# A change to a kernel

A Trainium2 kernel in raw Bass. Each change is traced through the code before it is run; then its result is given, and at the end why.

## The inputs

From the reference program:

~~~python
D_MODEL = 1024
BATCH = 1
SEQ = 256
DEPTH = 1
D_MIX = D_MODEL
D_ATT = D_MIX // 2
ATT_HEAD_DIM = 64
ATT_HEADS = D_ATT // ATT_HEAD_DIM
D_MLSTM = D_MIX - D_ATT
MLSTM_HEADS = 4
MLSTM_HEAD_DIM = D_MLSTM // MLSTM_HEADS
IN_WIDTH = 3 * D_ATT + 4 * D_MLSTM + 2 * MLSTM_HEADS
MOBA_BLOCK = 256
MOBA_TOPK = 3
MOBA_Q_CHUNK = 32
ROPE_THETA = 10000.0
MLSTM_CHUNK = 128
CONV_WIDTH = 4
N_GROUPS = 4
EXPERTS_PER_GROUP = 8
N_EXPERTS = N_GROUPS * EXPERTS_PER_GROUP
TOP_K_EXPERTS = 2
D_EXPERT = 512
MOE_BLOCK_ROWS = 256
NORM_EPS = 1e-6
NEG_INF = -1e30
DEPTH_2 = 2
N_MEM = 256
EPS = 1e-6
SEQ_WIDTH = 2 * D_MODEL
XA_HEADS = 4
XA_HEAD_DIM = D_MODEL // XA_HEADS
XA_WIDTH = XA_HEADS * XA_HEAD_DIM
MIX_WIDTH = SEQ_WIDTH + XA_WIDTH
GLA_HEADS = 4
GLA_DK = (D_MODEL // 2) // GLA_HEADS
GLA_DV = SEQ_WIDTH // GLA_HEADS
GLA_RANK = 16
GLA_TAU = 16.0
GLA_CHUNK = 64
S5_GROUP = 16
S5_GROUPS = SEQ_WIDTH // S5_GROUP
S5_STATE = 64
S5_CHUNK = 128
S5_DT_MIN = 1e-3
S5_DT_MAX = 1e-1
def setup_inputs(seed=0):
    out = dict(first_inputs(seed))
    for name, value in second_inputs(seed + 1).items():
        if name != "x":
            out[name + "_2"] = value
    return out
def setup_inputs(seed=0):
    import zlib
    import numpy as np
    out = dict(_drawn_inputs(seed))
    spreads = {}
    factors = {'norm1_g': 5.428,
     'conv_b': 8.0,
     'attn_out_g': 7.101,
     'mlstm_out_g': 8.0,
     'norm2_g': 3.912,
     'b_rg': 8.0,
     'b_re': 7.808,
     'norm_w_2': 3.109,
     'mem_norm_w_2': 8.0,
     'gla_gate_bias_2': 2.916,
     'gla_out_norm_w_2': 6.811,
     's5_lam_re_2': 200.0,
     's5_b_glu_2': 64.0,
     'final_norm_w_2': 22.489,
     's5_lam_im_2': 25.304,
     's5_log_step_2': 27.68,
     's5_b_re_2': 35.664,
     's5_b_im_2': 35.544,
     's5_c_re_2': 35.08,
     's5_c_im_2': 35.136}
    for name, (base, spread) in spreads.items():
        noise = np.random.default_rng([zlib.crc32(name.encode()), seed]).standard_normal(out[name].shape)
        drawn = base * np.exp(spread * noise) if base else spread * noise
        out[name] = jnp.asarray(drawn.astype(out[name].dtype))
    for name, factor in factors.items():
        out[name] = (out[name] * factor).astype(out[name].dtype)
    return out
~~~

## The kernel

This version passes the check below. Parts that the changes do not touch are left out, as marked.

~~~python
from contextlib import ExitStack
import numpy as np
import concourse.bass as bass
from concourse import mybir
F32 = mybir.dt.float32
F32R = mybir.dt.float32r
BF16 = mybir.dt.bfloat16
I32 = mybir.dt.int32
U32 = mybir.dt.uint32
ALU = mybir.AluOpType
ACT = mybir.ActivationFunctionType
AX = mybir.AxisListType.X
P = 128
# ... lines 14 to 20 left out
RING = 3
TILE = 4096
PI = 3.1415925
TWO_PI = 2.0 * np.pi
# ... lines 25 to 28 left out
FRONT = ("A0", "A2", "A1", "A3", "Q", "K", "V", "U0", "A4", "U1", "A5", "VM", "OM", "A6", "A7", "M0", "A8", "A9",
# ... lines 30 to 32 left out
T_END_FIRST = len(FRONT)
T_GLA = T_END_FIRST + 1
T_GLA_OUT = T_GLA + 14
T_S5 = T_GLA_OUT + 6
# ... lines 37 to 64 left out
class Core:
    def __init__(self, nc, ctx, dram):
        self.nc, self.ctx, self.dram = nc, ctx, dram
        self.ring = self.sb("ring", [P, RING, TILE])
# ... lines 69 to 71 left out
        self.hT = self.sb("hT", [P, KD, TOK])
# ... lines 73 to 79 left out
        self.landed = [self.sem(f"weights_landed_{j}") for j in range(RING)]
        self.tile_done = self.sem("tile_done")
        self.stage_sems = []
    def sb(self, name, shape, dt=F32, ctx=None):
        return (ctx or self.ctx).enter_context(self.nc.sbuf_tensor(name, shape, dt))
    def sem(self, name):
        if self.stage_sems is None:
            return self.ctx.enter_context(self.nc.semaphore(name))
        self.stage_sems.append(self.nc.alloc_semaphore(name))
        return self.stage_sems[-1]
# ... lines 90 to 113 left out
def bc(ap, axis, n):
    ap = ap.unsqueeze(axis)
    shape = list(ap.shape)
    shape[axis] = n
    return ap.broadcast_to(shape)
def stream(k, sp, used_from, used_to):
    n0, n1 = used_from + RING, min(used_to + RING, T_END)
    def load(n, j):
        sp.wait_ge(k.tile_done, n - (RING - 1))
        sp.dma_start(k.ring[:, j, :], k.dram["weights"][n]).then_inc(k.landed[j], 16)
    body = (n1 - n0) // RING
    if body > 1:
        with sp.Fori(0, body) as i:
            for j in range(RING):
                sp.wait_ge(k.tile_done, i * RING + (n0 + j - (RING - 1)))
                sp.dma_start(k.ring[:, (n0 + j) % RING, :],
                             k.dram["weights"][bass.ds(i * RING + (n0 + j), 1)].rearrange("a p n -> (a p) n")
                             ).then_inc(k.landed[(n0 + j) % RING], 16)
        n0 += body * RING
    for n in range(n0, n1):
        load(n, n % RING)
# ... lines 135 to 144 left out
def range_reduce(dve, r, n, ang):
    dve.tensor_scalar(n, ang, 1.0 / TWO_PI, ROUND, ALU.mult, ALU.add)
    dve.drain()
    dve.tensor_scalar(n, n, -ROUND, None, ALU.add)
    dve.drain()
    dve.scalar_tensor_tensor(out=r, in0=n, scalar=-TWO_PI_A, in1=ang, op0=ALU.mult, op1=ALU.add)
    dve.drain()
    dve.scalar_tensor_tensor(out=r, in0=n, scalar=-TWO_PI_B, in1=r, op0=ALU.mult, op1=ALU.add)
    dve.drain()
    dve.scalar_tensor_tensor(out=r, in0=n, scalar=-TWO_PI_C, in1=r, op0=ALU.mult, op1=ALU.add)
    dve.drain()
    return dve.tensor_scalar(r, r, PI, -PI, ALU.min, ALU.max)
def quarter_turn(dve, r, n, angle):
    dve.tensor_scalar(n, angle, PI / 2, -TWO_PI, ALU.is_gt, ALU.mult)
    dve.tensor_scalar(r, angle, float(np.pi / 2), None, ALU.add)
    dve.drain()
    dve.tensor_tensor(r, r, n, ALU.add)
    dve.drain()
    return dve.tensor_scalar(r, r, PI, -PI, ALU.min, ALU.max)
class TwoBanks:
# ... lines 165 to 182 left out
    def full(self, p):
        if self.tile(p) is not None:
            return self.k.tile_done, self.tile(p) + 1
# ... lines 186 to 218 left out
        last = pe.matmul(banks.bank(p)[:, f:f + 1], part[:, f * P:(f + 1) * P], k.c("quarters")[:, 0:1],
                         start=True, stop=True)
# ... lines 221 to 226 left out
def stage_mix(k, a):
    nc, d = k.nc, k.dram
    with ExitStack() as ctx:
        sb = lambda n, s, dt=F32: k.sb(n, s, dt, ctx=ctx)
# ... lines 231 to 245 left out
        ang, red, redc, turns = (r1[:, 1024 + 64 * i:1088 + 64 * i].rearrange("p (t n) -> p t n", t=TT) for i in range(4))
# ... lines 247 to 282 left out
        with nc.Block() as block:
            @block.sync
            def _(sp):
# ... lines 286 to 308 left out
            def _(pe):
# ... lines 310 to 460 left out
            def _(act):
# ... lines 462 to 550 left out
            def _(pool):
                pool.memset(q4[:], 0.0).then_inc(q4_zeroed, 1)
                pool.wait_ge(x_summed, TT)
                rsqrt_mean(k, pool, rstd_x[:], ss_x[:], D).then_inc(x_rstd_ready, 1)
                pool.wait_ge(mem_summed, TT)
                rsqrt_mean(k, pool, rstd_m[:], ss_m[:], D).then_inc(mem_rstd_ready, 1)
                for i, (heads, width) in enumerate(((slice(0, 8), 64), (slice(8, 12), 128))):
                    pool.wait_ge(squares, i + 1)
                    pool.tensor_scalar(hr[:, :, heads], hs[:, :, heads], 1.0 / width, EPS, ALU.mult, ALU.add)
                    pool.drain()
                    for t in range(TT):
                        last = pool.tensor_tensor(out=hr[:, t, heads], in0=hr[:, t, heads],
                                                  in1=k.c("minus_half")[:, heads], op=ALU.pow)
                    last.then_inc(rstd_ready, 1)
            @block.vector
            def _(dve):
# ... lines 567 to 809 left out
def load_expert(k, sp, a, e, j):
    for h in range(2):
        at = slice(h * TILE // 2, (h + 1) * TILE // 2)
        ring = a["ring2"] if e == 0 else k.ring
        sp.dma_start(ring[:, j, at], k.dram["experts"][3 * e + j][:, at]).then_inc(a["expert_landed"][e][j][h], 16)
def stage_route(k, a):
    with ExitStack() as ctx:
        sb = lambda name, s, dt=F32: k.sb(name, s, dt, ctx=ctx)
# ... lines 818 to 836 left out
        with k.nc.Block() as block:
            @block.sync
            def _(sp):
# ... lines 840 to 857 left out
            def _(pe):
# ... lines 859 to 900 left out
            def _(pool):
                pool.memset(a["y"][:], 0.0)
                pool.memset(a["selT"][:], 0.0)
                pool.drain()
                pool.sem_inc(zeroed, 1)
                pool.wait_ge(summed, TT)
                rsqrt_mean(k, pool, rstd[:], ss[:], D).then_inc(rstd_ready, 1)
            @block.scalar
            def _(act):
# ... lines 910 to 932 left out
            def _(dve):
# ... lines 934 to 1020 left out
def stage_experts(k, a):
    S2, HALF = 2 * SLOTS, TILE // 2
    with ExitStack() as ctx:
        sb = lambda name, s, dt=F32: k.sb(name, s, dt, ctx=ctx)
# ... lines 1025 to 1032 left out
        landed, rings = a["expert_landed"], (a["ring2"], k.ring)
# ... lines 1034 to 1042 left out
        with k.nc.Block() as block:
            @block.sync
            def _(sp):
                n_pass = passes(sp)
                def load(b, step, tile):
                    for j in range(3):
                        sp.wait_ge(done, step * 3 + (j + 1 + DONE0))
                        for h in range(2):
                            at = slice(h * HALF, (h + 1) * HALF)
                            sp.dma_start(rings[b][:, j, at], tile(j)[:, at]).then_inc(landed[b][j][h], 16)
# ... lines 1053 to 1065 left out
            def _(pe):
# ... lines 1067 to 1131 left out
            def _(act):
                n_pass = passes(act)
                with act.Fori(0, n_pass) as p:
                    with act.Fori(0, N_EXP // 2) as i:
                        for b in range(2):
                            s = p * N_EXP + i * 2 + b
                            act.wait_ge(done, s * 3 + (2 + DONE0))
                            act.activation(gate[:], h_ps[lower, :], ACT.Silu).then_inc(silu_done, 1)
                            act.wait_ge(selT_done, s + 2)
                            act.copy(selT[:, b, :], selT_ps).then_inc(selT_ready, 1)
                            act.wait_ge(act_turned, s + 1)
                            act.copy(act_t[:], actT_ps).then_inc(act_t_ready, 1)
                            act.wait_ge(done, s * 3 + (3 + DONE0))
                            act.copy(y[:], y_ps).then_inc(y_ready, 1)
            @block.vector
            def _(dve):
# ... lines 1148 to 1176 left out
def stage_first_end(k, a):
    with ExitStack() as ctx:
# ... lines 1179 to 1186 left out
        with k.nc.Block() as block:
            @block.vector
            def _(dve):
# ... lines 1190 to 1209 left out
            def _(act):
                for t in range(TT):
                    for i, (sem, src, junk) in enumerate(((x_ready, k.x, sq), (xg_ready, xg, sq_g))):
                        act.wait_ge(sem, t + 1)
                        act.activation(junk[:, t], src[:, t], ACT.Square, accum_out=ss[:, t, i:i + 1]).then_inc(summed, 1)
                for t in range(TT):
                    act.wait_ge(*((half_done, 1) if t == 0 else (k.tile_done, T_END_FIRST + 1)))
                    act.activation(a["vm"][:, t, 512:1024], k.ps[:, 6 + t, :], ACT.Copy).then_inc(vm_out, 1)
            @block.gpsimd
            def _(pool):
                for t in range(TT):
                    pool.wait_ge(summed, 2 * t + 1)
                    mean, tiny, both, turn_by, keep_by = (stat[:, t, i:i + 1] for i in range(5))
                    pool.tensor_scalar(mean, ss[:, t, 0:1], 1.0 / D, EPS, ALU.mult, ALU.add)
                    pool.drain()
                    pool.tensor_scalar(tiny, mean, EPS, None, ALU.mult)
                    pool.tensor_tensor(out=keep_by, in0=mean, in1=k.c("minus_half")[:, 0:1], op=ALU.pow)
                    pool.wait_ge(summed, 2 * t + 2)
                    pool.tensor_scalar(both, ss[:, t, 1:2], 1.0 / D, None, ALU.mult)
                    pool.drain()
                    pool.tensor_tensor(both, both, tiny, ALU.add)
                    pool.drain()
                    pool.tensor_tensor(out=turn_by, in0=both, in1=k.c("minus_half")[:, 0:1], op=ALU.pow
                                       ).then_inc(rstd_ready, 1)
            @block.tensor
            def _(pe):
                k.wait_tile(pe, T_END_FIRST)
                w = k.slot(T_END_FIRST)
                def memory_half(t, kks):
                    for kk in kks:
                        last = pe.matmul(k.ps[:, 6 + t, :], k.memT[:, kk, t * P:(t + 1) * P], w[:, kk, :],
                                         start=(kk == 0), stop=(kk == KD - 1), skip_group_check=True)
                    return last
                memory_half(0, range(KD)).then_inc(half_done, 1)
                memory_half(1, range(KD // 2))
                for t in range(TT):
                    pe.wait_ge(scaled, t + 1)
                    for f in range(KD):
                        last = pe.transpose(tps[:, t, f // 4, f % 4], xn[:, t, f * P:(f + 1) * P], k.c("ident"))
                        if f % 4 == 3:
                            last.then_inc(turned, 1)
                memory_half(1, range(KD // 2, KD)).then_inc(k.tile_done, 1)
# ... lines 1252 to 1274 left out
class Strassen:
# ... lines 1276 to 1283 left out
    def sum_weights(self, eng, i):
        n = self.first + i
        b11, b12, b21, b22 = self.weights_of(i)
        t1, t2, t4 = self.weight_sums[i % 2]
        eng.wait_ge(self.k.landed[n % RING], 16 * (n // RING + 1))
        if i >= self.fresh:
            eng.wait_ge(self.k.tile_done, n - 1)
# ... lines 1291 to 1295 left out
        eng.tensor_tensor(t4, b21, t2, ALU.subtract).then_inc(self.weights_ready, 1)
    def factors(self, i, rows, row_sums):
# ... lines 1298 to 1300 left out
        t1, t2, t4 = self.weight_sums[i % 2]
# ... lines 1302 to 1312 left out
class GateTiles(Strassen):
    def __init__(self, k, rows, row_sums, weight_sums, ctx):
        super().__init__(k, "glu", T_GLU, weight_sums, 2)
        self.rows, self.row_sums = rows, row_sums
        self.rows_ready, self.bank_done, self.bank_read, self.gate_summed = (
            k.sem(f"glu_{n}") for n in ("rows_ready", "bank_done", "bank_read", "summed"))
# ... lines 1319 to 1326 left out
    def pe_tile(self, pe, i):
# ... lines 1328 to 1332 left out
        for p in self.PRODUCTS:
# ... lines 1334 to 1340 left out
            if p == self.PRODUCTS[-1]:
                last.then_inc(k.tile_done, 1)
# ... lines 1343 to 1362 left out
    def dve_last_bank(self, dve, n):
        c11, c12, _c21, _c22 = self.quarters_of(n)
        dve.wait_ge(self.k.tile_done, self.first + 2 * n + 2)
# ... lines 1366 to 1368 left out
        dve.sem_inc(self.gate_summed, 1)
# ... lines 1370 to 1375 left out
class TokenTiles(Strassen):
    def __init__(self, k, name, first, src, row_sums, weight_sums, quarters, spare):
# ... lines 1378 to 1380 left out
        (self.rows_ready, self.part_done, self.p1_out, self.c11_out, self.u2_out, self.c22_out, self.rest_out) = (
            k.sem(f"{name}_{n}") for n in ("rows_ready", "part_done", "p1_out", "c11_out", "u2_out", "c22_out", "rest_out"))
# ... lines 1383 to 1406 left out
    def pe_second(self, pe, i):
# ... lines 1408 to 1410 left out
        self.pe_products(pe, i, 1, ("p4", "p3"), False).then_inc(self.k.tile_done, 1)
# ... lines 1412 to 1426 left out
    def dve_rest(self, dve, i):
        _c11, c12, c21, _c22 = self.quarters(i)
        dve.wait_ge(self.k.tile_done, self.first + i + 1)
# ... lines 1430 to 1432 left out
class OutProjection(Strassen):
    def __init__(self, k, name, first, zT, bases, row_sums, weight_sums, ctx, fresh=2, sq=None):
# ... lines 1435 to 1437 left out
        self.rows_ready = [k.sem(f"{name}_out_rows_ready_{kb}") for kb in range(3)]
        self.bank_done = k.sem(f"{name}_out_bank_done")
        self.added = k.sem(f"{name}_out_added")
        self.summed = k.sem(f"{name}_out_squared")
# ... lines 1442 to 1445 left out
        self.rstd_ready = k.sem(f"{name}_out_rstd_ready")
# ... lines 1447 to 1459 left out
    def pe_tile(self, pe, i, products=Strassen.PRODUCTS):
# ... lines 1461 to 1466 left out
        for p in products:
# ... lines 1468 to 1472 left out
            if p == self.PRODUCTS[-1]:
                last.then_inc(k.tile_done, 1)
            elif self.ends(i) and p in ("p6", "p7", "p4"):
                last.then_inc(self.bank_done, 1)
    def dve_add(self, dve, n):
        x11, x12, x21, x22 = (self.k.x[:, t, n * 512 + TOK * h:n * 512 + TOK * h + TOK] for t in range(TT) for h in range(2))
        v, add = self.part[:], lambda x, y: dve.tensor_tensor(x, x, y, ALU.add)
# ... lines 1480 to 1498 left out
        dve.wait_ge(self.k.tile_done, self.first + max(i for i in range(6) if self.order[i][0] == n) + 1)
        add(x12, self.sum_of(n, "p3"))
        add(x11, self.sum_of(n, "p2")).then_inc(self.added, 1)
    def act_squares(self, act, n):
        for j, t in enumerate((1, 0)):
            act.wait_ge(self.added, 2 * n + j + 1)
            act.activation(self.sq[:], self.k.x[:, t, n * 512:(n + 1) * 512], ACT.Square,
                           accum_out=self.ss[:, t, n:n + 1]).then_inc(self.summed, 1)
            act.drain()
# ... lines 1508 to 1514 left out
def stage_gla_layer(k, a):
    with ExitStack() as ctx:
        sb = lambda n, s: k.sb(n, s, ctx=ctx)
# ... lines 1518 to 1525 left out
        decay, ss, rstd, junk = sb("decay", [P, 16]), sb("o_ss", [P, 8]), sb("o_rstd", [P, 8]), sb("o_sq", [P, 512])
# ... lines 1527 to 1530 left out
        lr, li, ls, th, red, redc, t1, t2, ar, ai = (sb(f"s5_{x}", [P, 64]) for x in (
# ... lines 1532 to 1537 stand in the diff
        small = pieces(qT[:], P) + pieces(kT[:], P) + pieces(endT[:].rearrange("p h t s -> p (h t) s"), P)
        small += [k.row("gla_bias").rearrange("p (k n) -> p k n", k=4)] + pieces(xqT[:], P)
        large = pieces(state[:], TOK) + pieces(eq[:], TOK) + pieces(qk[:], TOK) + pieces(ek[:], TOK)
        out = OutProjection(k, "gla", T_GLA_OUT, zT, (0, 4), (small[0:3], small[3:6], small[6:9]), (large[0:3], large[3:6]),
# ... lines 1542 to 1545 left out
        tiles = TokenTiles(k, "gla_tm", T_GLA, k.hT, pieces(xqT[:], P),
# ... lines 1547 to 1554 left out
        (low_in, half_done, z_silu, out_dve, out_act, r_done, rT_ready, g_pre, abs_ready, log_ready, g_ready, cum_done, exp_done,
         dec_ready, turned, qkT_ready, att_done, att_ready, upd_done, state_ready, tile_out, o_ready, o_copied, summed,
         rstd_ready, gated, o_turned, z_ready, scored, max_ready, xa_exp_done, p_ready, p_turned, pT_ready,
         xa_out) = (k.sem(n) for n in names)
        lam_in, dt_ready, args_ready, trig_ready, ab_ready, ab_turned, ab_copied, ab_out, s5_scaled, s5_turned = (
            k.sem(x) for x in ("lam_in", "dt_ready", "s5_args_ready", "s5_trig_ready", "s5_ab_ready", "s5_ab_turned",
# ... lines 1561 to 1574 left out
        def wait_half(engine, i):
            if i % 2:
                engine.wait_ge(k.tile_done, T_GLA + i // 2 + 1)
# ... lines 1578 to 1581 left out
        endT_ps = k.ps[:, 4, :].rearrange("p (h t s) -> p h t s", h=4, t=TT)
        cross_ps = k.ps[0:64, 0, :].rearrange("p (i s) -> p i s", i=8)
# ... lines 1584 to 1596 stand in the diff
                    m, h = T_GLA + i // 2, i % 2
                    if h == 0:
# ... lines 1599 to 1604 left out
                    if i < 2:
                        for kk in range(KD):
                            last = pe.matmul(bank, k.hT[:, kk, h * P:(h + 1) * P], w[:, kk, :],
# ... lines 1608 to 1613 left out
                    last.then_inc(k.tile_done if h else half_done, 1)
# ... lines 1615 to 1726 left out
                last.then_inc(xa_out, 1)
# ... lines 1728 to 1732 left out
                pe.wait_ge(ab_ready, 1)
                pe.wait_ge(out.added, 2)
                pe.transpose(k.ps[:, 0, 0:P], ab[:].rearrange("p c n -> p (c n)"), k.c("ident")).then_inc(ab_turned, 1)
# ... lines 1736 to 1744 left out
            def _(act):
# ... lines 1746 to 1763 left out
                act.activation(decay[:], k.ps[:, 0, 0:16], ACT.Exp).then_inc(exp_done, 1)
# ... lines 1765 to 1776 left out
                for i in range(6, TM_END):
                    silu(i)
                    if i < 8:
# ... lines 1780 to 1785 stand in the diff
                for i in range(8):
# ... lines 1787 to 1799 stand in the diff
                act.dma_start(k.dram["s5_ab_rows"].rearrange("c n p -> (c n) p"), ab_T[:]).then_inc(ab_out, 16)
                out.act_squares(act, 1)
            @block.gpsimd
            def _(pool):
                for i in range(1, TM_END):
# ... lines 1805 to 1810 stand in the diff
                def take(i):
# ... lines 1812 to 1820 left out
                dve.tensor_tensor(g, two(0), bc(k.row("gla_bias"), 1, TT), ALU.add)
# ... lines 1822 to 1888 left out
                dve.wait_ge(rstd_ready, 1)
# ... lines 1890 to 1895 stand in the diff
                    dve.wait_ge(z_silu, m + 1)
                    last = dve.tensor_tensor(o, o, z_tm[m], ALU.mult)
# ... lines 1898 to 1903 stand in the diff
                    dve.drain()
# ... lines 1905 to 1912 left out
                dve.reciprocal(rs[:], rs[:])
# ... lines 1914 to 1920 left out
                dve.wait_ge(xa_out, 1)
                z = zT[:, 16:24, :]
                dve.tensor_tensor(z, z, fm(hi), ALU.mult).then_inc(z_ready, 1)
# ... lines 1924 to 1971 stand in the diff
                out.dve_add(dve, 1)
                for j, t in enumerate((1, 0)):
# ... lines 1974 to 1976 left out
                for j, t in enumerate((1, 0)):
                    for b in range(2):
                        dve.wait_ge(s5_turned, 2 * j + b + 1)
                        dve.tensor_tensor(k.hT[:, 4 * b:4 * b + 4, t * P:(t + 1) * P], hT_ps[:, t, b],
                                          bc(gain[:, 4 * b:4 * b + 4], 2, P), ALU.mult)
def stage_s5_scan(k, a):
    with ExitStack() as ctx:
        sb = lambda name, s: k.sb(name, s, ctx=ctx)
# ... lines 1985 to 1999 stand in the diff
        u_of = lambda q: a["uT"][:, q, :].rearrange("p (c e) -> p e c", e=2)
        vr, vi = (k.ps[:, 0:4, c * S:(c + 1) * S] for c in range(2))
# ... lines 2002 to 2009 left out
        with k.nc.Block() as block:
            @block.sync
            def _(sp):
                def load_b(q):
                    sp.dma_start(b_fm[:, q % 2], k.dram["s5_b"][q]).then_inc(b_in[q % 2], 16)
                    for j in range(4):
# ... lines 2016 to 2022 stand in the diff
                    sp.wait_ge(k.tile_done, T_S5 + m - (RING - 1))
                    sp.dma_start(k.ring[:, (T_S5 + m) % RING, :], k.dram["weights"][T_S5 + m]
                                 ).then_inc(k.landed[(T_S5 + m) % RING], 16)
# ... lines 2026 to 2028 left out
                sp.dma_start(own[:], k.dram["pair_diag"]).then_inc(own_in, 16)
# ... lines 2030 to 2032 left out
                load_tile(RING)
                for q in range(N):
# ... lines 2035 to 2063 stand in the diff
                    m, h = T_S5 + i // 2, i % 2
                    if h == 0:
# ... lines 2066 to 2073 left out
                    if i < 28:
                        rhs = k.hT if i < 24 else k.memT
# ... lines 2076 to 2079 left out
                    last.then_inc(k.tile_done if h else half_done, 1)
                def bu(q):
                    pe.wait_ge(b_in[q % 2], 80 * (q // 2 + 1))
                    pe.wait_ge(ab_ready, q + 1)
                    pe.wait_ge(half_out, q // 2 + 1)
                    if q:
                        pe.wait_ge(bu_used, q)
                    for c in range(2):
                        for e, w in enumerate((ab, b_fm[:, q % 2])):
                            for j in range(4):
                                rows = slice(32 * j, 32 * j + 32)
                                last = pe.matmul(k.ps[:, j, c * S:(c + 1) * S], w[rows, c, :], u_of(q)[rows, e, :],
# ... lines 2092 to 2104 stand in the diff
                    pe.wait_ge(skip_ready, q + 1)
# ... lines 2106 to 2115 stand in the diff
                half(1)
                bu(0)
# ... lines 2118 to 2129 stand in the diff
                    b = q % 2
                    if q >= 2:
                        act.wait_ge(table_used, q - 1)
                    for j in range(4):
                        act.activation(sin[b][:, j, :], even, ACT.Copy, scale=a["turns"][:, 4 * q + j:4 * q + j + 1],
                                       bias=ROUND)
                    act.drain()
                    act.activation(sin[b][:], sin[b][:], ACT.Copy, bias=-ROUND).then_inc(n_ready, 1)
                def tables(q):
                    b = q % 2
                    act.wait_ge(frac_ready, q + 1)
                    act.activation(cos[b][:], sin[b][:], ACT.Abs)
                    act.drain()
                    act.activation(sin[b][:], sin[b][:], ACT.Sin, scale=6.2831845)
                    act.activation(cos[b][:], cos[b][:], ACT.Sin, scale=-6.2831845,
                                   bias=a["half_pi"][:]).then_inc(turn_ready, 1)
                def take(i):
                    act.wait_ge(k.tile_done if i % 2 else half_done, T_S5 + i // 2 + 1 if i % 2 else i // 2 + 1)
# ... lines 2148 to 2164 left out
            def _(dve):
                def fraction(q):
                    b = q % 2
                    dve.wait_ge(n_ready, q + 1)
                    for j in range(4):
                        last = dve.scalar_tensor_tensor(out=sin[b][:, j, :], in0=even,
                                                        scalar=a["turns"][:, 4 * q + j:4 * q + j + 1], in1=sin[b][:, j, :],
                                                        op0=ALU.mult, op1=ALU.subtract)
                    last.then_inc(frac_ready, 1)
                def step_in(q):
                    dve.wait_ge(b_in[q % 2], 80 * (q // 2 + 1))
                    b = b_fm[:, q % 2]
                    for c in range(2):
                        dve.tensor_tensor(t_ab[:, c], b, bc(a_fm[:, q % 2, c, :], 1, 2), ALU.mult)
                    dve.drain()
                    dve.tensor_tensor(ab[:, 0, :], t_ab[:, 0, 0, :], t_ab[:, 1, 1, :], ALU.subtract)
                    dve.tensor_tensor(ab[:, 1, :], t_ab[:, 0, 1, :], t_ab[:, 1, 0, :], ALU.add).then_inc(ab_ready, 1)
                def take_y(q):
                    dve.wait_ge(y_done, q + 1)
                    u, out = (x.rearrange("p e c -> p c e") for x in (
# ... lines 2185 to 2198 stand in the diff
                    dve.tensor_tensor(z_im[:], vi, cos[b][:], ALU.mult)
                    dve.tensor_tensor(t_re[:], vi, sin[b][:], ALU.mult)
                    dve.tensor_tensor(t_im[:], vr, sin[b][:], ALU.mult).then_inc(bu_used, 1)
                    if q < N - 1:
# ... lines 2203 to 2206 left out
                    dve.tensor_tensor(z_im[:], z_im[:], t_im[:], ALU.subtract)
                    dve.drain()
                    for j in range(4):
                        d = a["decay"][:, 4 * q + j:4 * q + j + 1].broadcast_to([P, S])
# ... lines 2211 to 2218 stand in the diff
                    dve.tensor_tensor(t_im[:], z_re[:], sin[b][:], ALU.mult)
                    dve.drain()
                    dve.sem_inc(table_used, 1)
# ... lines 2222 to 2227 stand in the diff
def stage_s5_out(k, a, out_dram):
    with ExitStack() as ctx:
        sb = lambda name, s: k.sb(name, s, ctx=ctx)
        sig, p, pT = sb("glu_sig", [P, 2, 4, TOK]), sb("xa1_p", [P, 8, TOK]), sb("xa1_pT", [P, 4, 2, TOK])
        mx, rs = sb("xa1_mx", [P, 8]), sb("xa1_rs", [P, 8])
        rows, rows_in = k.hold_rows(("final_norm",), ctx), k.sem("final_row_in")
        names = ("xa1_scored", "xa1_max_ready", "xa1_exp_done", "xa1_p_ready", "xa1_turned", "xa1_pT_ready", "xa1_out_done",
                 "y_gelu", "z_silu", "sig_ready", "z_ready", "xa1_z_ready", "sig_used", "stored", "normed", "gate_turned")
        (scored, max_ready, exp_done, p_ready, turned, pT_ready, out_done, y_gelu, z_silu, sig_ready, z_ready,
         xa_z_ready, sig_used, stored, normed, gate_turned) = (k.sem(n) for n in names)
# ... lines 2238 to 2251 left out
        with k.nc.Block() as block:
            @block.sync
            def _(sp):
                sp.dma_start(*rows).then_inc(rows_in, 16)
                stream(k, sp, T_GLU, T_END)
                for j, t in enumerate((1, 0)):
                    sp.wait_ge(normed, j + 1)
                    sp.dma_start(out_dram.rearrange("a (t p) d -> p (a t) d", p=P)[:, t, :], k.x[:, t, :]
                                 ).then_inc(stored, 16)
                sp.wait_ge(stored, 16 * TT)
            @block.tensor
            def _(pe):
# ... lines 2264 to 2307 left out
            def _(act):
# ... lines 2309 to 2328 left out
            def _(dve):
# ... lines 2330 to 2357 left out
                def gate(n):
# ... lines 2359 to 2362 left out
                    dve.sem_inc(sig_used, 1)
# ... lines 2364 to 2394 left out
            def _(pool):
                out.pool_rstd(pool)
# ... lines 2397 to 2401 left out
        a["coef"] = k.sb("s5_coef", [P, 4, 16, 2, 4], ctx=ctx)
# ... lines 2403 to 2443 left out
def s5_arrays(g):
# ... lines 2445 to 2448 left out
    b_by_state = np.zeros((16, 2, 64, 2, 4, 2, 16), np.float32)
# ... lines 2450 to 2464 left out
def kernel(**inputs):
# ... lines 2466 to 2491 left out
    weights = np.concatenate(groups, axis=0)
# ... lines 2493 to 2513 left out
    arrays = {
        "weights": weights, "experts": experts, "cols": cols, "rows": rows, **constants(),
# ... lines 2516 to 2523 left out
    fed, dram = {}, {}
# ... lines 2525 to 2530 stand in the diff
    return run_bass_kernel_spmd(nc, [fed], core_ids=[0]).results[0]["out_0"]
~~~

## The check

Each version is built for the chip and then run in the instruction-level simulator with its race detector on. The run must end, and the outputs must be finite and agree with the reference within bounds. A version can fail by a data race, a semaphore race, a deadlock, NaN or inf, wrong values, a read of memory that it has not written, or a refusal by the build. The simulator fills memory that was never written with NaN and refuses most reads of bytes that still belong to an earlier tile. The race detector takes semaphore waits and drains, with what follows from them, as order. Queue order serves between TensorE's matmuls and transposes, except in the row-tile case below; on another engine it does not order a compute instruction's write after an earlier compute instruction's read, whatever the distance. It also counts as data races, when nothing orders them, two engines on one PSUM bank and 32-partition quadrant, reads included; two matmuls from different row tiles of one tiling mode into one bank and quadrant; and two Pool instructions in which different Q7 cores both read or both write the same 16 partitions, the cores being counted from each operand's start partition. A wait on an engine's compute instruction covers its earlier compute instructions. Most reads of SBUF or PSUM bytes last written under another tensor's name are refused, padding included.

## Change 1, to the kernel above

~~~diff
--- before.py
+++ after.py
@@ -1532,6 +1532,12 @@
             "lam_re", "lam_im", "log_step", "th", "red", "redc", "t1", "t2", "ar", "ai"))
         ab, ab_T = sb("s5_ab", [P, 2, 64]), sb("s5_ab_rows_sb", [P, P])
         xn, zT = v[:, :, 0:1024], a["zT"]
+        c_bar, c_tmp = sb("c_bar_out", [P, 4, 2, 2, 4, 32]), sb("c_tmp", [P, 2, 2, 4, 32])
+        c_raw = [x.rearrange("p (q j c g) -> p q j c g", q=y, j=4, c=2) for x, y in (
+            (k.hT[:].rearrange("p f t -> p (f t)"), 8), (v[:, 0, 1024:2048], 4), (v[:, 1, 1024:2048], 4))]
+        raw_of = lambda q: c_raw[0][:, q] if q < 8 else c_raw[q // 4 - 1][:, q % 4]
+        c_ready, coef_ready = k.sem("s5_c_ready"), k.sem("s5_coef_ready")
+        c_in, c_out = [k.sem(f"s5_c_in_{h}") for h in range(3)], [k.sem(f"s5_c_out_{b}") for b in range(4)]
         flat = lambda x: x.rearrange("p a n -> p (a n)")
         pieces = lambda x, n: [flat(x)[:, i * 4 * n:(i + 1) * 4 * n].rearrange("p (k n) -> p k n", k=4)
                                for i in range(flat(x).shape[1] // (4 * n))]
@@ -1584,13 +1590,26 @@
         with k.nc.Block() as block:
             @block.sync
             def _(sp):
+                def load(n):
+                    sp.wait_ge(k.tile_done, n - (RING - 1))
+                    sp.dma_start(k.ring[:, n % RING, :], k.dram["weights"][n]).then_inc(k.landed[n % RING], 16)
                 sp.dma_start(w_rank[:], k.dram["w_rank"]).then_inc(low_in, 16)
                 sp.dma_start(w_up[:], k.dram["w_up"]).then_inc(low_in, 16)
                 sp.dma_start(*rows).then_inc(low_in, 16)
                 for dst, name in ((lr, "lam_re_s"), (li, "lam_im_s"), (ls, "log_step_s")):
                     sp.dma_start(dst[:], k.dram[name]).then_inc(lam_in, 16)
-                stream(k, sp, T_END_FIRST, T_S5)
+                stream(k, sp, T_END_FIRST, T_GLA_OUT)
+                for h, q in ((0, 0), (1, 8), (2, 12)):
+                    n = 8 if h == 0 else 4
+                    if h == 1:
+                        load(T_GLA_OUT + RING)
+                        sp.wait_ge(xa_out, 1)
+                    sp.dma_start(c_raw[h], k.dram["s5_c"][q:q + n].rearrange("q p j c g -> p q j c g")).then_inc(c_in[h], 16)
+                for n in range(T_GLA_OUT + RING + 1, T_S5 + RING):
+                    load(n)
                 sp.wait_ge(ab_out, 16)
+                for b in range(4):
+                    sp.wait_ge(c_out[b], 16 * 4)
             @block.tensor
             def _(pe):
                 def half(i):
@@ -1780,6 +1799,12 @@
                         tiles.act_c11(act, i + 2)
                     if i == 6:
                         tiles.act_p1(act, 9)
+                act.wait_ge(lam_in, 48)
+                act.activation(ls[:], ls[:], ACT.Exp).then_inc(dt_ready, 1)
+                act.wait_ge(args_ready, 1)
+                act.activation(a["decay"][:], a["decay"][:], ACT.Exp)
+                act.activation(ai[:], red[:], ACT.Sin)
+                act.activation(ar[:], redc[:], ACT.Sin).then_inc(trig_ready, 1)
                 for i in range(FM, HALVES):
                     take(i)
                 act.wait_ge(max_ready, 1)
@@ -1787,13 +1812,11 @@
                     last = act.activation(p[:, i, :], s_ps[:, i, :], ACT.Exp, bias=mx[:, i:i + 1], scale=1.0 / 16.0,
                                           accum_out=rs[:, i:i + 1])
                 last.then_inc(xa_exp_done, 1)
-                act.wait_ge(lam_in, 48)
-                act.activation(ls[:], ls[:], ACT.Exp).then_inc(dt_ready, 1)
-                act.wait_ge(args_ready, 1)
-                act.activation(a["decay"][:], a["decay"][:], ACT.Exp)
-                act.activation(ai[:], red[:], ACT.Sin)
-                act.activation(ar[:], redc[:], ACT.Sin).then_inc(trig_ready, 1)
-                out.act_squares(act, 0)
+                for q in range(16):
+                    if q == 10:
+                        out.act_squares(act, 0)
+                    act.wait_ge(c_ready, q + 1)
+                    act.dma_start(k.dram["s5_c_bar"][q], c_bar[:, q % 4].rearrange("p c e j g -> p (c e j g)")).then_inc(c_out[q % 4], 16)
                 act.wait_ge(ab_turned, 1)
                 act.activation(ab_T[:], k.ps[:, 0, 0:P], ACT.Copy).then_inc(ab_copied, 1)
                 act.wait_ge(ab_copied, 1)
@@ -1805,6 +1828,21 @@
                     tiles.sum_weights(pool, i)
                 pool.wait_ge(summed, 8)
                 rsqrt_mean(k, pool, rstd[:], ss[:], 512).then_inc(rstd_ready, 1)
+                pool.wait_ge(coef_ready, 1)
+                for q in range(16):
+                    pool.wait_ge(c_in[0 if q < 8 else q // 4 - 1], 16)
+                    b = q % 4
+                    if q >= 4:
+                        pool.wait_ge(c_out[b], 16 * (q // 4))
+                    c_re, c_im = (bc(raw_of(q)[:, :, c, :], 1, 2) for c in range(2))
+                    cr, neg_cr, neg_ci = (bc(a["coef"][:, i, q], 3, 32) for i in (0, 2, 3))
+                    pool.tensor_tensor(c_bar[:, b, 0], c_re, cr, ALU.mult)
+                    pool.tensor_tensor(c_bar[:, b, 1], c_re, neg_ci, ALU.mult)
+                    pool.tensor_tensor(c_tmp[:, 0], c_im, neg_ci, ALU.mult)
+                    pool.tensor_tensor(c_tmp[:, 1], c_im, neg_cr, ALU.mult)
+                    pool.drain()
+                    pool.tensor_tensor(c_bar[:, b], c_bar[:, b], c_tmp[:], ALU.add).then_inc(c_ready, 1)
+                    pool.drain()
                 out.pool_rstd(pool)
             @block.vector
             def _(dve):
@@ -1890,6 +1928,14 @@
                 normalise(0)
                 tiles.dve_rest(dve, 9)
                 normalise(1)
+                dve.wait_ge(dt_ready, 1)
+                dve.tensor_tensor(a["decay"][:], lr[:], ls[:], ALU.mult)
+                dve.tensor_tensor(th[:], li[:], ls[:], ALU.mult)
+                dve.drain()
+                range_reduce(dve, red[:], t1[:], th[:])
+                dve.drain()
+                dve.tensor_scalar(a["turns"][:], red[:], 1.0 / TWO_PI, None, ALU.mult)
+                quarter_turn(dve, redc[:], t1[:], red[:]).then_inc(args_ready, 1)
                 dve.drain()
                 for m in range(4):
                     o = v[:, :, m * 512:(m + 1) * 512]
@@ -1898,6 +1944,40 @@
                     if m % 2:
                         last.then_inc(gated, 1)
                 dve.drain()
+                dve.wait_ge(trig_ready, 1)
+                dve.tensor_tensor(ab[:, 0, :], ar[:], a["decay"][:], ALU.mult)
+                dve.tensor_tensor(ab[:, 1, :], ai[:], a["decay"][:], ALU.mult)
+                dve.tensor_tensor(t1[:], lr[:], lr[:], ALU.mult)
+                dve.tensor_tensor(t2[:], li[:], li[:], ALU.mult)
+                dve.drain()
+                dve.sem_inc(ab_ready, 1)
+                dve.tensor_tensor(a["decay"][:], a["decay"][:], a["decay"][:], ALU.mult)
+                dve.tensor_scalar(ar[:], ab[:, 0, :], -1.0, None, ALU.add)
+                dve.tensor_tensor(t1[:], t1[:], t2[:], ALU.add)
+                dve.drain()
+                dve.reciprocal(t1[:], t1[:])
+                dve.tensor_tensor(th[:], ar[:], lr[:], ALU.mult)
+                dve.tensor_tensor(red[:], ab[:, 1, :], li[:], ALU.mult)
+                dve.tensor_tensor(redc[:], ab[:, 1, :], lr[:], ALU.mult)
+                dve.tensor_tensor(t2[:], ar[:], li[:], ALU.mult)
+                dve.drain()
+                dve.tensor_tensor(th[:], th[:], red[:], ALU.add)
+                dve.tensor_tensor(redc[:], redc[:], t2[:], ALU.subtract)
+                dve.drain()
+                pairs = lambda x: x.rearrange("p (q j) -> p q j", j=4)
+                coef_re, coef_im = a["coef"][:, 0], a["coef"][:, 1]
+                dve.tensor_tensor(coef_re[:, :, 0, :], pairs(th[:]), pairs(t1[:]), ALU.mult)
+                dve.tensor_tensor(coef_im[:, :, 0, :], pairs(redc[:]), pairs(t1[:]), ALU.mult)
+                dve.drain()
+                dve.tensor_tensor(pairs(th[:]), coef_re[:, :, 0, :], pairs(ab[:, 0, :]), ALU.mult)
+                dve.tensor_tensor(pairs(t2[:]), coef_im[:, :, 0, :], pairs(ab[:, 1, :]), ALU.mult)
+                dve.tensor_tensor(pairs(red[:]), coef_re[:, :, 0, :], pairs(ab[:, 1, :]), ALU.mult)
+                dve.tensor_tensor(pairs(redc[:]), coef_im[:, :, 0, :], pairs(ab[:, 0, :]), ALU.mult)
+                dve.drain()
+                dve.tensor_tensor(coef_re[:, :, 1, :], pairs(th[:]), pairs(t2[:]), ALU.subtract)
+                dve.tensor_tensor(coef_im[:, :, 1, :], pairs(red[:]), pairs(redc[:]), ALU.add)
+                dve.drain()
+                dve.tensor_scalar(a["coef"][:, 2:4], a["coef"][:, 0:2], -1.0, None, ALU.mult).then_inc(coef_ready, 1)
                 for r in range(2):
                     dve.wait_ge(o_turned, KD * (r + 1))
                     dve.tensor_copy(zT[:, 8 * r:8 * r + 8, :], fm(lo)).then_inc(z_ready, 1)
@@ -1924,48 +2004,6 @@
                 dve.drain()
                 out.dve_rows(dve, 2)
                 out.sum_weights(dve, 3)
-                dve.wait_ge(dt_ready, 1)
-                dve.tensor_tensor(a["decay"][:], lr[:], ls[:], ALU.mult)
-                dve.tensor_tensor(th[:], li[:], ls[:], ALU.mult)
-                dve.drain()
-                range_reduce(dve, red[:], t1[:], th[:])
-                dve.drain()
-                dve.tensor_scalar(a["turns"][:], red[:], 1.0 / TWO_PI, None, ALU.mult)
-                quarter_turn(dve, redc[:], t1[:], red[:]).then_inc(args_ready, 1)
-                dve.wait_ge(trig_ready, 1)
-                dve.tensor_tensor(ab[:, 0, :], ar[:], a["decay"][:], ALU.mult)
-                dve.tensor_tensor(ab[:, 1, :], ai[:], a["decay"][:], ALU.mult)
-                dve.tensor_tensor(t1[:], lr[:], lr[:], ALU.mult)
-                dve.tensor_tensor(t2[:], li[:], li[:], ALU.mult)
-                dve.drain()
-                dve.sem_inc(ab_ready, 1)
-                dve.tensor_tensor(a["decay"][:], a["decay"][:], a["decay"][:], ALU.mult)
-                dve.tensor_scalar(ar[:], ab[:, 0, :], -1.0, None, ALU.add)
-                dve.tensor_tensor(t1[:], t1[:], t2[:], ALU.add)
-                dve.drain()
-                dve.reciprocal(t1[:], t1[:])
-                dve.tensor_tensor(th[:], ar[:], lr[:], ALU.mult)
-                dve.tensor_tensor(red[:], ab[:, 1, :], li[:], ALU.mult)
-                dve.tensor_tensor(redc[:], ab[:, 1, :], lr[:], ALU.mult)
-                dve.tensor_tensor(t2[:], ar[:], li[:], ALU.mult)
-                dve.drain()
-                dve.tensor_tensor(th[:], th[:], red[:], ALU.add)
-                dve.tensor_tensor(redc[:], redc[:], t2[:], ALU.subtract)
-                dve.drain()
-                pairs = lambda x: x.rearrange("p (q j) -> p q j", j=4)
-                coef_re, coef_im = a["coef"][:, 0], a["coef"][:, 1]
-                dve.tensor_tensor(coef_re[:, :, 0, :], pairs(th[:]), pairs(t1[:]), ALU.mult)
-                dve.tensor_tensor(coef_im[:, :, 0, :], pairs(redc[:]), pairs(t1[:]), ALU.mult)
-                dve.drain()
-                dve.tensor_tensor(pairs(th[:]), coef_re[:, :, 0, :], pairs(ab[:, 0, :]), ALU.mult)
-                dve.tensor_tensor(pairs(t2[:]), coef_im[:, :, 0, :], pairs(ab[:, 1, :]), ALU.mult)
-                dve.tensor_tensor(pairs(red[:]), coef_re[:, :, 0, :], pairs(ab[:, 1, :]), ALU.mult)
-                dve.tensor_tensor(pairs(redc[:]), coef_im[:, :, 0, :], pairs(ab[:, 0, :]), ALU.mult)
-                dve.drain()
-                dve.tensor_tensor(coef_re[:, :, 1, :], pairs(th[:]), pairs(t2[:]), ALU.subtract)
-                dve.tensor_tensor(coef_im[:, :, 1, :], pairs(red[:]), pairs(redc[:]), ALU.add)
-                dve.drain()
-                dve.tensor_scalar(a["coef"][:, 2:4], a["coef"][:, 0:2], -1.0, None, ALU.mult)
                 out.dve_add(dve, 0)
                 out.sum_weights(dve, 4)
                 out.sum_weights(dve, 5)
@@ -1985,15 +2023,16 @@
         S = TOK // 2
         b_fm, b_sm, a_fm = sb("b_raw", [P, 2, 2, P]), sb("b_by_state", [P, 2, 2, P]), sb("s5_a_rows", [P, 2, 2, P])
         ab, t_ab = sb("ab_bar", [P, 2, P]), sb("ab_tmp", [P, 2, 2, P])
-        craw, cb, ct = sb("c_raw", [P, 2, 4, 2, 32]), sb("c_bar", [P, 2, 2, 2, 4, 32]), sb("c_tmp", [P, 2, 2, 4, 32])
+        cb = sb("c_bar", [P, 3, 2, 2, 4, 32])
         skip, own = sb("skip", [P, P]), sb("pair_diag", [P, P])
         sin, cos = ([sb(f"s5_{x}{i}", [P, 4, S]) for i in range(2)] for x in ("sin", "cos"))
         z_re, z_im, t_re, t_im = (sb(f"s5_{x}", [P, 4, S]) for x in ("z_re", "z_im", "t_re", "t_im"))
-        x_re, x_im = (sb(f"s5_{x}", [P, 4, S + 1]) for x in ("x_re", "x_im"))
-        b_in, c_in, bs_in = ([k.sem(f"s5_{x}_in_{i}") for i in range(2)] for x in ("b", "c", "b_by_state"))
-        names = ("own_in", "c_bar_ready", "ab_bar_ready", "bu_done", "bu_used", "n_ready", "frac_ready", "turn_ready",
+        x_re, x_im = (sb(f"s5_{x}", [P, 2, 4, S + 1]) for x in ("x_re", "x_im"))
+        b_in, bs_in = ([k.sem(f"s5_{x}_in_{i}") for i in range(2)] for x in ("b", "b_by_state"))
+        cb_in = [k.sem(f"s5_c_bar_in_{i}") for i in range(3)]
+        names = ("own_in", "ab_bar_ready", "bu_done", "bu_used", "n_ready", "frac_ready", "turn_ready",
                  "table_used", "rotated", "skip_done", "skip_ready", "y_done", "y_out", "first_half_done", "half_out")
-        (own_in, cb_ready, ab_ready, bu_done, bu_used, n_ready, frac_ready, turn_ready, table_used, rotated, skip_done,
+        (own_in, ab_ready, bu_done, bu_used, n_ready, frac_ready, turn_ready, table_used, rotated, skip_done,
          skip_ready, y_done, y_out, half_done, half_out) = (k.sem(f"s5_{x}") for x in names)
         N = 16
         even = k.c("iota256").rearrange("p (c e) -> p e c", e=2)[:, 0, :]
@@ -2016,7 +2055,7 @@
                         sp.dma_start(a_fm[32 * j:32 * j + 32, q % 2], k.dram["s5_ab_rows"][:, 4 * q + j, :]
                                      .partition_broadcast(32)).then_inc(b_in[q % 2], 16)
                 def load_c(q):
-                    sp.dma_start(craw[:, q % 2], k.dram["s5_c"][q]).then_inc(c_in[q % 2], 16)
+                    sp.dma_start(cb[:, q % 3].rearrange("p c e j g -> p (c e j g)"), k.dram["s5_c_bar"][q]).then_inc(cb_in[q % 3], 16)
                 def load_bs(q):
                     sp.dma_start(b_sm[:, q % 2], k.dram["s5_b_by_state"][q]).then_inc(bs_in[q % 2], 16)
                 def load_tile(m):
@@ -2035,29 +2074,14 @@
                     if q + 2 < N:
                         sp.wait_ge(bu_done, q + 1)
                         load_b(q + 2)
-                        sp.wait_ge(cb_ready, q + 1)
+                        if q:
+                            sp.wait_ge(y_done, q)
                         load_c(q + 2)
                         sp.wait_ge(skip_done, q + 1)
                         load_bs(q + 2)
                     for i in halves_of[q]:
                         if i % 2:
                             load_tile(i // 2 + RING)
-            @block.gpsimd
-            def _(pool):
-                for q in range(N):
-                    b = q % 2
-                    pool.wait_ge(c_in[b], 16 * (q // 2 + 1))
-                    if q >= 2:
-                        pool.wait_ge(y_done, q - 1)
-                    c_re, c_im = (bc(craw[:, b, :, c, :], 1, 2) for c in range(2))
-                    cr, neg_cr, neg_ci = (bc(a["coef"][:, i, q], 3, 32) for i in (0, 2, 3))
-                    pool.tensor_tensor(cb[:, b, 0], c_re, cr, ALU.mult)
-                    pool.tensor_tensor(cb[:, b, 1], c_re, neg_ci, ALU.mult)
-                    pool.tensor_tensor(ct[:, 0], c_im, neg_ci, ALU.mult)
-                    pool.tensor_tensor(ct[:, 1], c_im, neg_cr, ALU.mult)
-                    pool.drain()
-                    pool.tensor_tensor(cb[:, b], cb[:, b], ct[:], ALU.add).then_inc(cb_ready, 1)
-                    pool.drain()
             @block.tensor
             def _(pe):
                 def half(i):
@@ -2092,13 +2116,13 @@
                                                  start=(e == 0), stop=(e == 1), skip_group_check=True)
                     last.then_inc(bu_done, 1)
                 def skip_product(q):
-                    pe.wait_ge(cb_ready, q + 1)
+                    pe.wait_ge(cb_in[q % 3], 16 * (q // 3 + 1))
                     pe.wait_ge(bs_in[q % 2], 16 * (q // 2 + 1))
                     if q >= 2:
                         pe.wait_ge(y_out, q - 1)
                     for c in range(2):
                         last = pe.matmul(k.ps[:, 4 + q % 2, 2 * S:3 * S], b_sm[:, q % 2, c, :],
-                                         cb[:, q % 2, c, 0].rearrange("p j g -> p (j g)"), start=(c == 0), stop=(c == 1),
+                                         cb[:, q % 3, c, 0].rearrange("p j g -> p (j g)"), start=(c == 0), stop=(c == 1),
                                          skip_group_check=True)
                     last.then_inc(skip_done, 1)
                 def y(q):
@@ -2106,10 +2130,10 @@
                     pe.wait_ge(rotated, q + 1)
                     out = k.ps[:, 4 + q % 2, :]
                     pe.matmul(out[:, 0:S], skip[:], u_of(q)[:, 0, :], start=True, stop=False, skip_group_check=True)
-                    for c, x in enumerate((x_re, x_im)):
+                    for c, x in enumerate((x_re[:, q % 2], x_im[:, q % 2])):
                         for e in range(2):
                             for j in range(4):
-                                last = pe.matmul(out[32 * j:32 * j + 32, e * S:(e + 1) * S], cb[:, q % 2, c, 1 - e, j, :],
+                                last = pe.matmul(out[32 * j:32 * j + 32, e * S:(e + 1) * S], cb[:, q % 3, c, 1 - e, j, :],
                                                  x[:, j, e:e + S], start=False, stop=(c == 1), skip_group_check=True)
                     last.then_inc(y_done, 1)
                 half(0)
@@ -2118,12 +2142,14 @@
                 for q in range(N):
                     now = halves_of[q]
                     half(now[0])
+                    if q:
+                        y(q - 1)
                     if q < N - 1:
                         bu(q + 1)
                     skip_product(q)
                     for i in now[1:]:
                         half(i)
-                    y(q)
+                y(N - 1)
             @block.scalar
             def _(act):
                 def numbers(q):
@@ -2185,14 +2211,14 @@
                         u_of(q), k.ps[:, 4 + q % 2, 0:TOK].rearrange("p (e c) -> p e c", e=2)))
                     dve.scalar_tensor_tensor(out=u, in0=u, in1=out, scalar=k.col("s5_d", q),
                                              op0=ALU.mult, op1=ALU.add).then_inc(y_out, 1)
-                dve.memset(x_re[:, :, 0:1], 0.0)
-                dve.memset(x_im[:, :, 0:1], 0.0)
+                dve.memset(x_re[:, :, :, 0:1], 0.0)
+                dve.memset(x_im[:, :, :, 0:1], 0.0)
                 fraction(0)
                 step_in(0)
                 dve.wait_ge(own_in, 16)
                 for q in range(N):
                     b = q % 2
-                    e_re, e_im = x_re[:, :, 1:], x_im[:, :, 1:]
+                    e_re, e_im = x_re[:, b, :, 1:], x_im[:, b, :, 1:]
                     dve.wait_ge(turn_ready, q + 1)
                     dve.wait_ge(bu_done, q + 1)
                     dve.tensor_tensor(z_re[:], vr, cos[b][:], ALU.mult)
@@ -2211,8 +2237,6 @@
                         dve.tensor_tensor_scan(z_re[:, j, :], d, z_re[:, j, :], 0.0, ALU.mult, ALU.add)
                         dve.tensor_tensor_scan(z_im[:, j, :], d, z_im[:, j, :], 0.0, ALU.mult, ALU.add)
                     dve.drain()
-                    if q:
-                        take_y(q - 1)
                     dve.tensor_tensor(e_re, z_re[:], cos[b][:], ALU.mult)
                     dve.tensor_tensor(e_im, z_im[:], cos[b][:], ALU.mult)
                     dve.tensor_tensor(t_re[:], z_im[:], sin[b][:], ALU.mult)
@@ -2222,6 +2246,8 @@
                     dve.tensor_tensor(e_re, e_re, t_re[:], ALU.subtract)
                     dve.tensor_tensor(e_im, e_im, t_im[:], ALU.add).then_inc(rotated, 1)
                     dve.wait_ge(skip_done, q + 1)
+                    if q:
+                        take_y(q - 1)
                     dve.tensor_tensor(skip[:], k.ps[:, 4 + b, 2 * S:3 * S], own[:], ALU.mult).then_inc(skip_ready, 1)
                     dve.drain()
                 take_y(N - 1)
@@ -2525,6 +2551,7 @@
     for name, value in arrays.items():
         fed[f"in_{name}"] = np.ascontiguousarray(value)
         dram[name] = nc.dram_tensor(f"in_{name}", value.shape, mybir.dt.from_np(value.dtype), kind="ExternalInput").ap()
+    dram["s5_c_bar"] = nc.dram_tensor("s5_c_bar", (16, P, 512), F32).ap()
     dram["s5_ab_rows"] = nc.dram_tensor("s5_ab_rows", (2, 64, P), F32).ap()
     out = nc.dram_tensor("out_0", (1, TOK, D), F32, kind="ExternalOutput").ap()
     build(nc, dram, out)
~~~

### Trace

1. Hunks in order.
- GLA allocations: `c_bar_out` (4×512 fp32), `c_tmp` (512), views `c_raw` on `k.hT` and on `v[:, t, 1024:2048]`, semaphores `c_ready`, `coef_ready`, `c_in[3]`, `c_out[4]`.
- GLA SP: `stream` stops at T_GLA_OUT, then three `s5_c` loads, explicit tile loads and waits on `c_out`.
- GLA ACT: the dt/trig block moves before the FM takes; 16 stores to `s5_c_bar`; `act_squares(0)` at q=10.
- GLA Pool: a 16-trip C-bar loop.
- GLA DVE: the argument and coefficient blocks move up, with `coef_ready`.
- S5: `cb` gets 3 slots loaded from DRAM, `x_re/x_im` 2 slots, the Pool block goes, PE runs `y(q-1)` one trip later, and `take_y` moves.
- A DRAM tensor `s5_c_bar` (16, P, 512).

2. Shapes. `hT` is [P,8,256] = 2048 columns, and 8 q × 4·2·32 = 2048. Each `v` part has 1024 = 4×256. `raw_of(q)[:, :, c, :]` is [P,4,32], broadcast on axis 1 to [P,2,4,32]. `coef[:, i, q]` is [P,2,4], broadcast to [P,2,4,32]. `c_bar[:, b, 0]` is [P,2,4,32]. `raw_of(11)` is `c_raw[1][:, 3]` and `raw_of(12)` is `c_raw[2][:, 0]`; the index `q // 4 - 1` gives 1 and 2. All operands are SBUF fp32, legal on Pool. The layout (c e j g) is written and read alike.

3. Is `hT` free when load h=0 overwrites it? The last `stream` load is n = T_GLA_OUT+2, waiting `tile_done` ≥ T_GLA_OUT, so tile T_GLA_OUT-1 is finished. The GLA tile matmuls on `k.hT` belong to tiles below T_GLA_OUT. The row sums of `hT` precede PE through `rows_ready`. The end-of-stage DVE write of `hT` waits `s5_turned`, behind the normalisation and `pool_rstd`, which follows the Pool loop. Both directions are ordered.

4. Is `v[:, :, 1024:2048]` free at h=1? SP waits `xa_out`. DVE waits `o_turned` up to 16 before its softmax reciprocal and the later `xa_out` wait. The PE lines between are left out, but probabilities must pass through DVE before the attention product, so `xa_out` follows the transposes of `v`. `xn` is columns 0:1024, disjoint. Whether `sq` or another hidden scratch lies in the upper half is not printed.

5. Can SP's `xa_out` wait starve PE of weights? `stream` has loaded tiles T_GLA_OUT to +2, and `load(T_GLA_OUT + RING)` adds +3 before the wait. Four out tiles are available. Six tiles over three row groups make two per group, so four tiles do not use cross-attention rows. The order table is left out; likely the four available include those that PE needs before `xa_out`. The remaining loads run n = T_GLA_OUT+4 to T_S5+2, the same last tile as the old stream.

6. Does the moved ACT block form a cycle? ACT waits `args_ready`; DVE gives it after `normalise(1)` and `dt_ready`. DVE's earlier work needs `dve_rest(9)` and `act_p1(9)`, and `act_p1` stands in the silu loop, before the moved block. The silus for m=0..3 are i=6..9, also before. ACT then gets `args_ready`, gives `trig_ready`, and DVE continues after gating. PE may stall on FM banks meanwhile, but nothing DVE needs before `args_ready` is printed as depending on FM takes.

7. DVE moved data: `lr`, `li` arrive by `lam_in`, which ACT waits before `dt_ready`. `red`, `redc` are rewritten only after `trig_ready`. `decay` is squared after ACT's exp, the two products and a drain. `ab` is not rewritten after `ab_ready`. The last coefficient write increments `coef_ready`, with 0:2 drained before. Pool waits it.

8. Store ring. Pool trips q=0..3 take no `c_out` wait; q=4 waits `c_out[0]` ≥ 16; q=15 waits `c_out[3]` ≥ 48. ACT issues store q after `c_ready` ≥ q+1. Store q+4 cannot be in flight with store q on one semaphore, since Pool waited the first. SP waits 64 on each. `c_tmp` is read by the add, then `pool.drain()` precedes the next write.

9. ACT at q=8 sits until `xa_out`, and at q=10 until `added` ≥ 2. `xa_exp_done` has already been given, and `dve_add(0)` needs PE tiles, not `act_squares(0)`. Pool can reach q=13 and stop on `c_out[2]`; nothing before `pool_rstd` needs it. The `ab` copy follows later, with no printed out tile needing it earlier than `added` 2.

10. S5 PE and DVE by hand. PE q=0: half, bu(1), skip(0). DVE q=0: rotated 1, `skip_done` 1, skip_ready 1. PE q=1: y(0), bu(2), skip(1). DVE q=1: rotated 2, `skip_done` ≥ 2, take_y(0) on `y_done` 1, skip_ready 2. PE q=2: y(1), bu(3), skip(2) after `y_out` ≥ 1. The last is y(15) after the loop, then take_y(15). No cycle: bu(q+1) needs `bu_used` q+1 and step_in(q+1), early in DVE trip q.

11. Slots. `x_re[q%2]` rewritten at DVE trip q needs y(q-2); take_y(q-2) at trip q-1 waited `y_done` ≥ q-1. Both zero columns are set by the four-dimensional memsets. `skip` is overwritten at trip q after `y_done` ≥ q. `cb` slot (q+2)%3 is slot (q-1)%3: SP waits `y_done` ≥ q, covering y(q-1) and the earlier skip_product(q-1). At q=0 slot 2 is fresh. PE waits 16·(q//3+1); q=15 waits slot 0 at 96, its sixth load.

12. PSUM. skip(q) and y(q) share bank 4+q%2. y(q) runs before skip(q+1), which uses the other bank. skip(q+2)'s `start` waits `y_out` ≥ q+1, so take_y(q) has read. DVE reads skip(q) before `skip_ready`, and y(q) waits it. While DVE reads y(q-1)'s bank, PE's next writer there is skip(q+1), waiting `y_out` ≥ q. y(q)'s `start=True` clears the bits, so its e=1 half overwrites, then adds. No collision.

13. Does the new SP wait `y_done` ≥ q block anything? The following `skip_done` ≥ q+1 already lies after y(q-1) in PE order, so it adds no dependency. Ring tiles are requested three ahead. The removed Pool waits on `y_done` are replaced by this one.

14. `s5_c_bar` crosses stages: all 16 stores are covered by SP's `c_out` waits, and SP issues the reads. The Trainium skill's DMA page says the full completion count means the data has landed, which is what 64 gives.

15. Space: GLA grows by 8 KiB + 2 KiB; S5 by about 2 KiB (`cb` +2, x +4, `craw` -2, `ct` -2). The totals cannot be formed. The DRAM shape of `s5_c` is also unseen, though its old load filled a [P,4,2,32] slice.

16. Weighing: no fault is found. The riskiest new access is the load into `v[:, t, 1024:2048]`, closed by `sp.wait_ge(xa_out, 1)`; what remains is space in the GLA stage and hidden scratch use. The forecast is that it passes.

Verdict before the run: it passes the check (chance of passing: 80 in 100).

### Result

The version passed the check. It also gave the right result on a Trainium2 chip.

## Why change 1 passed

A near version failed with a semaphore race:

~~~text
SemaphoreRace: Pool (I-3497) waits for semaphore $106 s5_c_out >= 16, which can be met by Activation (I-3339) (incremented it to 16) and also by Activation (I-3345) (incremented it to 64): on hardware the wait may pass after either.
~~~

From that version to this one:

~~~diff
--- before.py
+++ after.py
@@ -1537,5 +1537,6 @@
             (k.hT[:].rearrange("p f t -> p (f t)"), 8), (v[:, 0, 1024:2048], 4), (v[:, 1, 1024:2048], 4))]
         raw_of = lambda q: c_raw[0][:, q] if q < 8 else c_raw[q // 4 - 1][:, q % 4]
-        c_in, c_ready, c_out, coef_ready = (k.sem(f"s5_c_{x}") for x in ("in", "ready", "out", "coef_ready"))
+        c_ready, coef_ready = k.sem("s5_c_ready"), k.sem("s5_coef_ready")
+        c_in, c_out = [k.sem(f"s5_c_in_{h}") for h in range(3)], [k.sem(f"s5_c_out_{b}") for b in range(4)]
         flat = lambda x: x.rearrange("p a n -> p (a n)")
         pieces = lambda x, n: [flat(x)[:, i * 4 * n:(i + 1) * 4 * n].rearrange("p (k n) -> p k n", k=4)
@@ -1604,9 +1605,10 @@
                         load(T_GLA_OUT + RING)
                         sp.wait_ge(xa_out, 1)
-                    sp.dma_start(c_raw[h], k.dram["s5_c"][q:q + n].rearrange("q p j c g -> p q j c g")).then_inc(c_in, 16)
+                    sp.dma_start(c_raw[h], k.dram["s5_c"][q:q + n].rearrange("q p j c g -> p q j c g")).then_inc(c_in[h], 16)
                 for n in range(T_GLA_OUT + RING + 1, T_S5 + RING):
                     load(n)
                 sp.wait_ge(ab_out, 16)
-                sp.wait_ge(c_out, 16 * 16)
+                for b in range(4):
+                    sp.wait_ge(c_out[b], 16 * 4)
             @block.tensor
             def _(pe):
@@ -1815,5 +1817,5 @@
                         out.act_squares(act, 0)
                     act.wait_ge(c_ready, q + 1)
-                    act.dma_start(k.dram["s5_c_bar"][q], c_bar[:, q % 4].rearrange("p c e j g -> p (c e j g)")).then_inc(c_out, 16)
+                    act.dma_start(k.dram["s5_c_bar"][q], c_bar[:, q % 4].rearrange("p c e j g -> p (c e j g)")).then_inc(c_out[q % 4], 16)
                 act.wait_ge(ab_turned, 1)
                 act.activation(ab_T[:], k.ps[:, 0, 0:P], ACT.Copy).then_inc(ab_copied, 1)
@@ -1829,8 +1831,8 @@
                 pool.wait_ge(coef_ready, 1)
                 for q in range(16):
-                    pool.wait_ge(c_in, 16 if q < 8 else 48)
+                    pool.wait_ge(c_in[0 if q < 8 else q // 4 - 1], 16)
                     b = q % 4
                     if q >= 4:
-                        pool.wait_ge(c_out, 16 * (q - 3))
+                        pool.wait_ge(c_out[b], 16 * (q // 4))
                     c_re, c_im = (bc(raw_of(q)[:, :, c, :], 1, 2) for c in range(2))
                     cr, neg_cr, neg_ci = (bc(a["coef"][:, i, q], 3, 32) for i in (0, 2, 3))
~~~

The place most easily broken is the reuse of the four `c_bar` slots. ACT issues the stores for q=0..3 on `c_ready` alone, so four DMAs can be in flight when Pool's q=4 must know that store 0 has left slot 0.

The near version counted all stores on one `c_out`. At q=4, `pool.wait_ge(c_out, 16 * (q - 3))` asks for 16 out of a possible 64. The message names that wait, with increments reaching 16 and 64; the two Activation instructions are likely the stores for q=0 and q=3.

The deciding rule is on the Trainium skill's DMA page: up to 16 engines finish independently, so two in-flight DMAs sharing a semaphore can fill each other's count. Pool could then overwrite a slot still being read. That damage was not run on a chip.

Here `.then_inc(c_out[q % 4], 16)` and `pool.wait_ge(c_out[b], 16 * (q // 4))` leave one store per semaphore: store q+4 needs `c_ready` from a Pool trip that already waited for store q. Splitting `c_in` removes the same sharing: load h=1 waits for `xa_out`, not for load h=0, so the old wait for 16 could mix them. No message shows that one. The old totals, 48 and 256, were sound.

The trace in hindsight. Step 8 decided it: "Store q+4 cannot be in flight with store q on one semaphore". It does not apply the same test to `c_in`, where each semaphore now takes one load.

Step 9 is false in "Pool can reach q=13 and stop on c_out[2]": q=13 waits `c_out[1]` ≥ 48, met by stores 1, 5 and 9, issued before `act_squares`. The stop on `c_out[2]` is q=14, which needs store 10.

Step 5 guesses the tile order, step 6 the silu indices, and steps 3 and 4 rest partly on left-out waits. The pass settles, for the check, the scratch use in `v`, the unseen `s5_c` shape and the space in step 15.

To carry over. When a change keeps several DMAs in flight through a slot ring, check that no intermediate semaphore wait can be filled by increments that it does not count: each of those must be ordered after the wait or after the increments that it counts. One semaphore per slot with its previous DMA waited for does this, and a wait for the total leaves no such increment.
